# A change to a kernel

A Trainium2 kernel in raw Bass. Each change is traced through the code before it is run; then its result is given, and at the end why.

## The inputs

From the reference program:

~~~python
D_MODEL = 2048
BATCH = 1
SEQ = 256
DEPTH = 1
PLE_DIM = 256
A_HEADS = 16
A_KV_GROUPS = 4
A_REP = A_HEADS // A_KV_GROUPS
HEAD_DIM = 64
A_WIDTH = A_HEADS * HEAD_DIM
A_KV_WIDTH = A_KV_GROUPS * HEAD_DIM
CMP_LEN = 32
CMP_STRIDE = 16
CMP_RATIO = CMP_LEN // CMP_STRIDE
SEL_BLOCK = 64
SEL_TOP_N = 16
WINDOW = 512
Q_BLOCK = 128
FORCE_BONUS = 1000.0
B_WIDTH = D_MODEL // 2
B_GROUPS = 8
B_GROUP_DIM = B_WIDTH // B_GROUPS
B_CHUNK = 128
N_BRANCHES = 2
NEG = -1e30
EPS = 1e-6
IN_SPLITS = [A_WIDTH,
             6 * A_KV_WIDTH,
             3 * A_HEADS,
             A_WIDTH,
             2 * B_WIDTH,
             B_WIDTH,
             N_BRANCHES * D_MODEL]
IN_WIDTH = int(sum(IN_SPLITS))
SPLIT_IDX = [int(c) for c in np.cumsum(IN_SPLITS)[:-1]]
DEPTH_2 = 2
N_META = 16
GRID_W = 64
EPS_2 = 1e-5
N_EVEN = (DEPTH_2 + 1) // 2
N_ODD = DEPTH_2 // 2
SSD_HEAD_DIM = 64
SSD_WIDTH = D_MODEL
SSD_HEADS = SSD_WIDTH // SSD_HEAD_DIM
SSD_GROUPS = 8
SSD_STATE = 128
def setup_inputs(seed=0):
    out = dict(first_inputs(seed))
    for name, value in second_inputs(seed + 1).items():
        if name != "x":
            out[name + "_2"] = value
    return out
def setup_inputs(seed=0):
    import zlib
    import numpy as np
    out = dict(_drawn_inputs(seed))
    spreads = {}
    factors = {'cmp_pe_k': 8.0,
     'cmp_w1_k': 3.673,
     'cmp_w2_k': 3.627,
     'cmp_pe_v': 5.703,
     'ln_v_g': 7.526,
     'ln_v_b': 8.0,
     'sgu_b': 4.974,
     'e_norm_g_2': 3.155,
     'e_conv_b_2': 3.18,
     'e_ssd_norm_g_2': 4.87,
     'e_dw_b_2': 7.323,
     'e_ln_g_2': 8.0,
     'e_ln_b_2': 8.0,
     'o_norm_g_2': 8.0,
     'o_rpb_2': 8.0,
     'final_norm_g_2': 22.166,
     'e_D_2': 37.911}
    for name, (base, spread) in spreads.items():
        noise = np.random.default_rng([zlib.crc32(name.encode()), seed]).standard_normal(out[name].shape)
        drawn = base * np.exp(spread * noise) if base else spread * noise
        out[name] = __import__('jax').numpy.asarray(drawn.astype(out[name].dtype))
    for name, factor in factors.items():
        out[name] = (out[name] * factor).astype(out[name].dtype)
    return out
~~~

## The kernel

This version passes the check below. Parts that the changes do not touch are left out, as marked.

~~~python
# ... lines 1 to 4 stand in the diff
R = mybir.dt.float32r
ALU = mybir.AluOpType
ACT = mybir.ActivationFunctionType
AX = mybir.AxisListType
ds = bass.ds
P = 128
D = 2048
DT = D // P
S1 = 256
META = 16
T2 = S1 + META
HD = 64
NEG = -1e30
HEADS, GROUPS = 16, 4
CMP_LEN, CMP_STRIDE = 32, 16
NC = S1 // CMP_STRIDE - 1
# ... lines 21 to 25 left out
SH, SG, SN = 32, 8, 128
# ... lines 27 to 30 left out
C_GATE = AW + 6 * GROUPS * HD
# ... lines 32 to 45 left out
CH = 2048
# ... lines 47 to 49 left out
_STREAMS = [("kvc", 1, 4, 2), ("qa", 1, 4, 2), ("qb", 1, 4, 2), ("kvs", 1, 4, 2), ("gate", 0, 1, 1), ("kvw", 1, 4, 2), ("za", 2, 8, 4), ("uv", 4, 16, 8), ("zb", 2, 8, 4),
# ... lines 51 to 54 left out
            ("v", 4, 16, 8), ("k", 4, 16, 8), ("q", 4, 16, 8), ("z3", 4, 16, 8), ("o3", 4, 16, 8)]
class Stream:
    def __init__(self, name, its, chunks, pairs, c0, p0):
        self.name, self.its, self.chunks, self.pairs, self.c0, self.p0 = name, its, chunks, pairs, c0, p0
        self.end = c0 + chunks
        self.ppi = pairs // its if its else pairs
ST = {}
_c = _p = 0
for _n, _i, _k, _q in _STREAMS:
    ST[_n] = Stream(_n, _i, _k, _q, _c, _p)
    _c += _k
    _p += _q
CHUNKS = _c
_SPLITS = [("h1", 4), ("oa1", 4), ("ob1", 4), ("p", 1), ("merged", 4), ("x1", 4), ("h2", 4), ("ya", 4),
           ("yb", 4), ("h3", 4), ("o3", 4)]
SPL = {}
_g = 0
for _n, _k in _SPLITS:
    SPL[_n] = (_g, _k)
    _g += _k
SSD_COLS = [(0, 0, 0, T2, 0), (0, 1, P, T2, 272), (1, 0, 0, P, 416), (1, 1, 0, 2 * P, 544),
            (0, 2, 2 * P, T2, 800), (1, 2, 0, T2, 816)]
TMPC = {"gg": 0, "z2": 8}
class Lin:
    def __init__(self, it, m, a):
        self.it, self.m, self.a = it, m, a
    def __mul__(self, k):
        return Lin(self.it, self.m * k, self.a * k)
    def __add__(self, c):
# ... lines 84 to 107 stand in the diff
            return ctx.enter_context(nc.sbuf_tensor(name, shape, dt))
        sems = {}
        def S(name):
            if name not in sems:
                sems[name] = ctx.enter_context(nc.semaphore(name))
            return sems[name]
        raw = [sb(f"raw{i}", [P, CH]) for i in range(RING)]
        whi = [sb(f"whi{i}", [P, CH], R) for i in range(2)]
        wlo = [sb(f"wlo{i}", [P, CH], R) for i in range(2)]
        MH = sb("op_hi", [P, DT, T2], R)
        ML = sb("op_lo", [P, DT, T2], R)
        RES = sb("residual", [P, DT, T2])
        PC = sb("param_cols", [P, DT, NROW])
        ident = sb("ident", [P, P])
        ones = sb("ones", [P, P])
        triF = sb("tri_f", [P, P])
# ... lines 124 to 134 left out
        def ar(off, *dims):
# ... lines 136 to 138 left out
            assert off + n <= AN, (off, dims)
# ... lines 140 to 145 left out
        SQX = ar(16724, 2, 4, T2)
# ... lines 147 to 150 left out
        KSg = ar(6144, 2, GROUPS, S1)
# ... lines 152 to 167 left out
        KCD = ar(17376, GROUPS, NC)
# ... lines 169 to 208 left out
        assert q + 768 <= AN
# ... lines 210 to 247 left out
        SRC = {"kvc": (W_in, AW, 0), "qa": (W_in, 0, 0), "qb": (W_in, AW // 2, 0),
# ... lines 249 to 254 left out
               "z3": (W_oin, 3 * D, 0), "o3": (W_oout, 0, 0)}
# ... lines 256 to 262 left out
        def lo_wait(eng, c0, it, upto):
            eng.wait_ge(lo_dve, it * 4 + (c0 + upto + 1))
            eng.wait_ge(lo_pool, it * 4 + (c0 + upto + 1))
        def load_chunk(sp_eng, s, it, i, dst, src):
            c = s.c0 + i
            if not isinstance(it, int) or c + 4 * it >= RING:
                lo_wait(sp_eng, s.c0, it, i - RING)
            sp_eng.dma_start(dst, src).then_inc(landed[c % RING], 16)
        def load_stream(sp_eng, name, between=None):
            s = ST[name]
            w, col, row = SRC[name]
            per = s.chunks // s.pairs
            def body(it):
                for i in range(4):
                    r = row + 8 * (i % per)
                    at = it * (s.ppi * 256) + (col + 256 * (i // per))
                    cols = ds(at, 256) if not isinstance(at, int) else slice(at, at + 256)
# ... lines 280 to 290 stand in the diff
                return
            act.wait_ge(landed[c % RING], it * 16 + 16 * (c // RING + 1))
            if not isinstance(it, int) or c + 4 * it >= 2:
                act.wait_ge(chunk_done, it * 4 + c - 1)
            nc.scalar.activation(whi[c % 2][:, :], raw[c % RING][:, :], ACT.Copy).then_inc(hi_ready, 1)
        def split_lo(eng, s, it, i, eng_is_dve):
            c = s.c0 + i
            cut = CUT // 2 if s.name in ("xs", "bc") else CUT
            own, sem, part = (nc.vector, lo_dve, slice(0, cut)) if eng_is_dve else (nc.gpsimd, lo_pool, slice(cut, CH))
            if isinstance(it, int) and c + 4 * it >= CHUNKS:
                return
            eng.wait_ge(hi_ready, it * 4 + c + 1)
            own.tensor_tensor(wlo[c % 2][:, part], raw[c % RING][:, part], whi[c % 2][:, part].bitcast(F),
                              ALU.subtract).then_inc(sem, 1)
        def halves(eng, kind, s, it, i):
            if kind == "act":
                split_hi(eng, s, it, i)
# ... lines 308 to 325 stand in the diff
            evac(it, j, (s.p0 + j) % 2)
        def stream_side(eng, kind, name, evac=None, steps=None, per=0, extra=None):
            s = ST[name]
            def body(it):
                n = s.ppi
                for i in range(4):
                    halves(eng, kind, s, it, i + 2)
                    if (i + 1) % (4 // n) == 0 and evac is not None:
                        evacuate(eng, s, it, i, evac)
                    if extra is not None:
                        extra(it, i)
            run_loop(eng, s, body, steps, per)
        def multiply(pe, s, it, i, n, NT, off=0, tile0=0, need=None):
            cpp = s.chunks // s.pairs
            c = s.c0 + i
# ... lines 341 to 346 left out
            for k in range(8):
                t = tile0 + 8 * (i % cpp) + k
                if need is not None and n == 0 and j == 0:
                    g0, groups = SPL[need]
                    per = 8 * cpp // groups
                    if (t - tile0) % per == 0:
                        pe.wait_ge(ml_ready, g0 + (t - tile0) // per + 1)
                wh = hi8[c % 2][:, k, n * P:(n + 1) * P]
                wl = lo8[c % 2][:, k, n * P:(n + 1) * P]
                xh, xl = MH[:, t, off:off + NT], ML[:, t, off:off + NT]
                o = ps[:, b + n, 0:NT]
                nc.tensor.matmul(o, wh, xh, start=(i % cpp == 0 and k == 0), stop=False)
                nc.tensor.matmul(o, wh, xl, start=False, stop=False)
                mm = nc.tensor.matmul(o, wl, xh, start=False, stop=(i % cpp == cpp - 1 and k == 7))
            if n == 1:
                mm.then_inc(chunk_done, 1)
        def stream_pe(pe, name, NT=S1, off=0, tile0=0, need=None):
            s = ST[name]
            def body(it):
# ... lines 366 to 376 stand in the diff
            pe.wait_ge(acc_free, s.p0 - 1 + SEED)
            lo_wait(pe, c, 0, 0)
            wh = whi[c % 2][:, 0:DT * n].rearrange("p (t n) -> p t n", t=DT)
            wl = wlo[c % 2][:, 0:DT * n].rearrange("p (t n) -> p t n", t=DT)
            for i, (tok, m) in enumerate(toks):
                o = ps[0:m, 2 * (s.p0 % 2), n * i:n * i + n]
                for t in range(DT):
                    xh, xl = MH[:, t, tok:tok + m], ML[:, t, tok:tok + m]
                    nc.tensor.matmul(o, xh, wh[:, t, :], start=(t == 0), stop=False)
                    nc.tensor.matmul(o, xl, wh[:, t, :], start=False, stop=False)
                    mm = nc.tensor.matmul(o, xh, wl[:, t, :], start=False, stop=(t == DT - 1))
            mm.then_inc(chunk_done, 1)
        def pairof(par):
            return slice(2 * par, 2 * par + 2)
        def split_op_act(act, name, src, hi, per, free_at=0, only=None):
# ... lines 392 to 394 left out
            for g in range(n) if only is None else [only]:
                act.wait_ge(src_ready, g0 + g + 1)
                nc.scalar.activation(hi(g), src(g), ACT.Copy).then_inc(mh_ready, 1)
        def split_op_dve(dve, name, src, hi, lo, g):
            g0, n = SPL[name]
            dve.wait_ge(mh_ready, g0 + g + 1)
            nc.vector.tensor_tensor(lo(g), src(g), hi(g).bitcast(F), ALU.subtract).then_inc(ml_ready, 1)
# ... lines 402 to 406 left out
        def norm_act(act, name, src, NT, by_group=None):
            e = NORM[name]
            for g in range(4):
                if by_group is not None:
# ... lines 411 to 436 left out
        def apply_dve(dve, v, name, src, row, NT, off=0, dst=None):
            g0, _ = SPL[name]
            at = (lambda g: SQX[:, g % 2, :, 0:NT]) if dst is None else dst
            for g in range(5):
                if g < 4:
                    if g >= 2 and dst is None:
                        dve.wait_ge(ml_ready, g0 + g - 1)
                    for t in range(4):
                        ins = nc.vector.scalar_tensor_tensor(
                            out=at(g)[:, t, :], in0=src(g)[:, t, :], scalar=PC[:, 4 * g + t, row:row + 1],
                            in1=rstd[:, 0:NT], op0=ALU.mult, op1=ALU.mult)
                    ins.then_inc(src_ready, 1)
                if g >= 1:
                    split_op_dve(dve, name, at, op(MH, NT), op(ML, NT), g - 1)
        block = ctx.enter_context(nc.Block())
        @block.sync
        def _(sp_eng):
# ... lines 454 to 467 left out
            for n in ("kvc", "qa", "qb", "kvs"):
                load_stream(sp_eng, n)
            s = ST["gate"]
            load_chunk(sp_eng, s, 0, 0, raw[s.c0 % RING][:, 0:DT * 48].rearrange("p (t n) -> p t n", t=DT),
                       W_in[:, :, C_GATE:C_ZA])
            for n in ("kvw", "za", "uv", "zb", "merge", "upa", "upb"):
                load_stream(sp_eng, n)
            s = ST["ple"]
            for i in range(2):
                load_chunk(sp_eng, s, 0, i, raw[(s.c0 + i) % RING][:, :].rearrange("p (t n) -> p t n", t=2),
                           W_ple[:, :, 1024 * i:1024 * i + 1024])
            for n in ("out1", "pgate", "gv"):
                load_stream(sp_eng, n)
            s = ST["dt"]
            load_chunk(sp_eng, s, 0, 0, raw[s.c0 % RING][:, 0:DT * 64].rearrange("p (t n) -> p t n", t=DT),
                       W_ein[:, :, E_DT:E_ZB])
            for n in ("gg", "xs", "bc"):
                load_stream(sp_eng, n)
            sp_eng.wait_ge(S("cum_rows_ready"), 2)
            for d in range(2):
                nc.sync.dma_start(cum_dram[d * SH:(d + 1) * SH, :], CF[0:SH, d, :]).then_inc(S("cum_stored"), 16)
            sp_eng.wait_ge(S("cum_stored"), 32)
            sp_eng.wait_ge(S("tri_free"), 1)
            def load_rows(it, gg):
                G = Lin(it, 2, gg)
                for hp in range(2):
                    sp_eng.wait_ge(S("rows_used"), G * 4 + (2 * hp - 2 + SEED))
# ... lines 495 to 497 left out
            load_stream(sp_eng, "zb2", between=lambda it, i: load_rows(it, i // 2) if i % 2 else None)
            for n in ("z2", "oa", "ob", "v", "k", "q"):
                load_stream(sp_eng, n)
            def load_bias(it, i):
                G = Lin(it, 4, i)
                for e in range(2):
                    sp_eng.wait_ge(S("bias_used"), G * 2 + (e - 1 + SEED))
# ... lines 505 to 510 left out
            load_stream(sp_eng, "z3", between=load_bias)
            load_stream(sp_eng, "o3")
            for part in range(4):
                cols = slice(512 * part, 512 * part + 512)
                sp_eng.wait_ge(S("out_ready"), 2 * part + 2)
                nc.sync.dma_start(out[0].rearrange("(t p) n -> p t n", p=P)[:, :, cols], onat[:, :, cols]) \
                    .then_inc(S("out_stored"), 16)
            sp_eng.wait_ge(S("out_stored"), 4 * 16)
        @block.gpsimd
        def _(pool):
# ... lines 521 to 599 left out
                g.sync()
                g.do(nc.gpsimd.affine_select(out=m[:, 16:64], in_=m[:, 16:64], compare_op=ALU.is_ge, fill=NEG,
                                             base=7 - 16, pattern=[[-1, 48]], channel_multiplier=1))
            g.sync()
            pool.sem_inc(S("bias_used"), SEED)
            side("k")
            side("q")
            def add_mask(it, i):
                G = Lin(it, 4, i)
                for e in range(2):
                    pool.wait_ge(S(f"bias_landed_{e}"), G * 64 + 64)
                    for qt in range(2):
                        b = BIAS[:, e, qt, META:T2].rearrange("p (j c) -> p j c", j=KH)
                        ins = nc.gpsimd.tensor_tensor(b, b, MW.unsqueeze(1).to_broadcast([P, KH, GRID]), ALU.add)
                    ins.then_inc(S("bias_ready"), 1)
            s = ST["z3"]
# ... lines 616 to 625 stand in the diff
        @block.scalar
        def _(act):
            a = Steps(act, S("act_step"))
            def side(name, evac=None, **kw):
                stream_side(act, "act", name, evac, **kw)
            def one(name, chunks=1):
                for i in range(chunks):
                    halves(act, "act", ST[name], 0, i + 2)
            def tiles(dst, it, j, ppi, n=2):
                return dst[:, ds(it * (2 * ppi) + 2 * j, n), :] if not isinstance(it, int) else \
                    dst[:, 2 * ppi * it + 2 * j:2 * ppi * it + 2 * j + n, :]
            def copy_to(dst, fn, name, NT, scale=1.0):
                ppi = ST[name].ppi
                def evac(it, j, par):
                    nc.scalar.activation(tiles(dst, it, j, ppi), ps[:, pairof(par), 0:NT], fn,
                                         scale=scale).then_inc(acc_free, 1)
# ... lines 642 to 681 left out
            act.wait_ge(chunk_done, ST["gate"].end)
            nc.scalar.activation(gates[:, :, :], ps[:, 2 * (ST["gate"].p0 % 2), 0:96].rearrange("p (a n) -> p a n", a=2),
                                 ACT.Sigmoid).then_inc(acc_free, 1)
            act.wait_ge(S("vcn_ready"), 1)
            for h in range(HEADS):
                r = NC * (h % 8)
                nc.scalar.dma_start(VCB[r:r + NC, h // 8, (h % 8) * HD:(h % 8 + 1) * HD],
                                    VCN[0:NC, (h // 4) * HD:(h // 4 + 1) * HD]).then_inc(S("vcb_landed"), 16)
            act.wait_ge(S("cmp_shifted"), 1)
            nc.scalar.activation(Pc, Pc, ACT.Exp).then_inc(S("cmp_exp"), 1)
            side("kvw", copy_to(qkvT[:, 16:20], ACT.Copy, "kvw", S1))
            act.wait_ge(S("pct_psum"), 1)
            nc.scalar.activation(PcT[0:120], ps[0:120, 6, :].rearrange("p (a b n) -> p a b n", a=2, b=2),
                                 ACT.Copy).then_inc(S("pct_ready"), 1)
            for qb in range(2):
                for half in range(2):
                    act.wait_ge(S("oc_psum"), 2 * qb + half + 1)
# ... lines 699 to 705 stand in the diff
                        b = u % 2
                        act.wait_ge(S("a_negmax"), G * 8 + (u + 1))
                        act.wait_ge(S("a_ptpsum"), G * 8 + (u - 1 + SEED))
                        nc.scalar.activation(Eb[:, b, 0:P], SCb[:, b, 0:P], ACT.Exp, bias=small[:, 2 * b:2 * b + 1],
                                             accum_out=small[:, 8 + 2 * b:9 + 2 * b])
                        nc.scalar.activation(Eb[:, b, P:384], SCb[:, b, P:384], ACT.Exp, bias=small[:, 2 * b + 1:2 * b + 2],
                                             accum_out=small[:, 9 + 2 * b:10 + 2 * b]).then_inc(S("a_exp"), 1)
                        act.wait_ge(S("a_ptpsum"), G * 8 + (u + 1 + SEED))
                        act.wait_ge(S("a_pv"), G * 8 + (u - 1 + SEED))
                        nc.scalar.activation(PTb[:, b, :], ps[:, 6, 0:384], ACT.Copy).then_inc(S("a_pt"), 1)
                        if u == 3:
                            halves(act, "act", za, it, 2 * gg + 2)
                    evacuate(act, za, it, 2 * gg + 1, za_to)
                    halves(act, "act", za, it, 2 * gg + 3)
            act.wait_ge(acc_free, ST["uv"].p0 + SEED)
# ... lines 721 to 738 left out
            split_op_act(act, "oa1", op(ZA, S1, 2), op(MH, S1, 2), 4, ST["merge"].end)
# ... lines 740 to 742 left out
            split_op_act(act, "p", lambda gg: pT, lambda gg: PH, 1, ST["upb"].end)
# ... lines 744 to 749 left out
            split_op_act(act, "merged", op(GM, S1), op(MH, S1), 4, ST["ple"].end)
            side("out1")
            split_op_act(act, "x1", op(RES, S1, off=META), op(MH, S1), 4, ST["out1"].end)
# ... lines 753 to 761 left out
            split_op_act(act, "h2", lambda gg: SQX[:, gg % 2], op(MH, T2), 4, ST["pgate"].end)
# ... lines 763 to 771 left out
            side("gg", via_tmp(ACT.Sigmoid, "gg", T2))
            side("xs")
            act.wait_ge(acc_free, ST["bc"].p0 + SEED)
            def silu_xs(it, j, par):
                x = XS[:, ds(it * 4 + 2 * j, 2), :]
                nc.scalar.activation(x, x, ACT.Silu).then_inc(S("xbc_ready"), 1)
            side("bc", silu_xs)
            act.wait_ge(acc_free, ST["zb2"].p0 + SEED)
            for half in range(2):
                bc = XBC[:, 16 + 8 * half:24 + 8 * half, :]
                nc.scalar.activation(bc, bc, ACT.Silu).then_inc(S("xbc_ready"), 1)
            act.wait_ge(S("xbc_ready"), 10)
            s = ST["zb2"]
            def zb2_to(G):
                def evac(it, j, par):
# ... lines 787 to 793 stand in the diff
                    nc.scalar.activation(CS, XBC[:, ds(G + 24, 1), :].rearrange("p a n -> p (a n)"), ACT.Copy)
                    nc.scalar.activation(XST, XS[:, ds(G * 2 + 0, 2), :], ACT.Copy).then_inc(S("staged"), 1)
                    act.wait_ge(S("x_psum"), G + 1)
                    a.do(nc.scalar.activation(XNAT[:, 0:2, :], ps[:, 4, :].rearrange("p (a n) -> p a n", a=2), ACT.Copy))
                    a.do(nc.scalar.activation(XNAT[0:META, 2, :], ps[0:META, 5, 0:S1], ACT.Copy))
                    a.sync()
                    act.sem_inc(S("xnat_ready"), 1)
                    for h in range(4):
                        act.wait_ge(S("seg_ready"), G * 4 + (h + 1))
                        nc.scalar.activation(SEG[:, h % 2, 0:800], SEG[:, h % 2, 0:800], ACT.Exp)
                        nc.scalar.activation(SEG[0:META, h % 2, 800:1088], SEG[0:META, h % 2, 800:1088], ACT.Exp).then_inc(S("seg_exp"), 1)
                        if h == 2:
                            halves(act, "act", s, it, 2 * gg + 2)
                    evacuate(act, s, it, 2 * gg + 1, zb2_to(G))
                    halves(act, "act", s, it, 2 * gg + 3)
            act.wait_ge(acc_free, ST["z2"].p0 + SEED)
            nc.scalar.activation(ZB2, ZB2, ACT.Silu).then_inc(S("zb2_silu"), 1)
            act.wait_ge(S("y_used"), 2 * SG + SEED)
# ... lines 812 to 818 left out
            split_op_act(act, "ya", op(XS, T2), op(MH, T2), 4, ST["z2"].end)
# ... lines 820 to 825 left out
            act.wait_ge(chunk_done, ST["oa"].end)
# ... lines 827 to 829 left out
                    for t in range(4 * gq, 4 * gq + 4):
                        ins = nc.scalar.activation(GU[:, t, :], GU[:, t, :], ACT.Silu, bias=PC[:, t, R_LNB:R_LNB + 1])
                    ins.then_inc(S("cf_silu"), 1)
                if gq >= 1:
                    split_op_act(act, "yb", op(GU, T2), op(MH, T2), 4, only=gq - 1)
            side("ob")
            act.wait_ge(S("even_done"), 8)
            norm_act(act, "h3", op(RES, T2), T2)
            split_op_act(act, "h3", lambda gg: SQX[:, gg % 2], op(MH, T2), 4, ST["ob"].end)
            side("v", copy_to(KT, ACT.Copy, "v", T2))
            for i in range(12):
                act.wait_ge(S("vo_psum"), i + 1)
                n = P if i % 3 < 2 else META
                nc.scalar.activation(VO[0:n, i % 3, 512 * (i // 3):512 * (i // 3) + 512], ps[0:n, 4 + i % 4, :],
                                     ACT.Copy).then_inc(S("vo_ready"), 1)
# ... lines 845 to 851 stand in the diff
                        act.wait_ge(S("n_negmax"), n)
                        for qt in range(2):
                            ins = nc.scalar.activation(SO[:, e, qt, :], SO[:, e, qt, :], ACT.Exp, bias=small[:, 16 + 2 * e + qt:17 + 2 * e + qt],
                                                       accum_out=small[:, 20 + 2 * e + qt:21 + 2 * e + qt])
                        ins.then_inc(S("n_exp"), 1)
                    def pair_done(h):
                        if h % 4 == 3:
                            evacuate(act, s, it, h // 2, z3_to)
                        halves(act, "act", s, it, h // 2 + 2)
                    soft_exp(e, H + 1)
                    if e == 0 and h > 0:
                        pair_done(h - 1)
                    act.wait_ge(S("n_ptpsum"), H + (1 + SEED))
                    act.wait_ge(S("n_pv"), H + SEED)
                    nc.scalar.activation(PT1, ps[:, 6, :].rearrange("p (a n) -> p a n", a=2), ACT.Copy)
# ... lines 867 to 872 left out
            split_op_act(act, "o3", op(QO, S1), op(MH, S1), 4, ST["z3"].end)
# ... lines 874 to 877 left out
        def _(dve):
# ... lines 879 to 885 left out
            def tl(it, j, ppi=2, base=0):
                if isinstance(it, int):
# ... lines 888 to 923 left out
            for gg in range(GROUPS):
# ... lines 925 to 958 left out
            for br in range(2):
                for gg in range(GROUPS):
# ... lines 961 to 978 left out
                                       op0=ALU.mult, op1=ALU.add).then_inc(S("a_biased"), 1)
                dve.wait_ge(S("a_biased"), G * 8 + (u + 1 + SEED))
                V.tensor_reduce(small[:, 2 * b:2 * b + 1], SCb[:, b, 0:P], AX.X, ALU.max, negate=True)
                V.tensor_reduce(small[:, 2 * b + 1:2 * b + 2], SCb[:, b, P:384], AX.X, ALU.max, negate=True).then_inc(S("a_negmax"), 1)
            def attn_acc(G, u):
                b, r = u % 2, u // 2
                dve.wait_ge(S("a_exp"), G * 8 + (u + 1 + SEED))
                v.do(V.reciprocal(small[:, 12 + 2 * b:14 + 2 * b], small[:, 8 + 2 * b:10 + 2 * b]))
                v.sync()
                v.do(V.tensor_tensor(small[:, 12 + 2 * b:14 + 2 * b].unsqueeze(2), small[:, 12 + 2 * b:14 + 2 * b].unsqueeze(2),
                                     gates[:, :, ds(G * 4 + (HEADS * (1 + b) + r), 1)], ALU.mult))
                v.sync()
                dve.wait_ge(S("a_pv"), G * 8 + (u + 1 + SEED))
                for qb in range(2):
                    o = ON[:, qb, ds(G * 256 + HD * r, HD)]
# ... lines 994 to 1000 stand in the diff
                    V.tensor_scalar(KST[0:HD], KSg[0:HD, :, ds(G + 0, 1), :].rearrange("p b a n -> p b (a n)"), 1.0, None, ALU.mult)
                    attn_stage(G, 0)
                    attn_stage(G, 1)
                    attn_soft(G, 0)
                    for u in range(8):
                        if u < 7:
                            attn_soft(G, u + 1)
                        if u % 2 == 0 and 1 <= u // 2 and u // 2 < 3:
                            attn_stage(G, u // 2 + 1)
                        attn_acc(G, u)
                        if u in (3, 7):
                            halves(dve, "dve", ST["za"], it, 2 * gg + 2 + u // 4)
            side("uv")
            dve.wait_ge(S("v_sum"), 1)
            v.do(V.tensor_scalar(ms[:, 0:S1], ps[:, 4, 0:S1], 1.0 / BW, None, ALU.mult))
# ... lines 1016 to 1062 left out
            def up_b(it, j, par):
# ... lines 1064 to 1066 left out
                dve.wait_ge(acc_free, (it * 4 if not isinstance(it, int) else 4 * it) + ST["upb"].p0 + j + 1 + SEED)
                v.do(V.tensor_tensor(ga, ga, gb, ALU.add))
            side("upa", up_a)
            side("upb", up_b, steps=v, per=4)
# ... lines 1071 to 1094 left out
            side("pgate", ple_add, steps=v, per=4)
# ... lines 1096 to 1107 left out
            def times(dst, name, NT, per=2, base=0):
# ... lines 1109 to 1118 left out
            dve.wait_ge(chunk_done, ST["dt"].end)
# ... lines 1120 to 1163 left out
            def conv5(name, half):
                def evac(it, j, par):
# ... lines 1166 to 1171 left out
                    for tap in (0, 1, 3, 4):
                        d = tap - 2
                        lo, hi = max(0, -d), T2 - max(0, d)
                        for k in range(2):
                            last = tap == 4 and k == 1
                            v.sync(0 if last else 1)
                            ins = V.scalar_tensor_tensor(out=o[k][:, lo:hi], in0=x[k][:, lo + d:hi + d], scalar=col(k, R_CW + 2 * tap + half),
                                                         in1=o[k][:, lo:hi], op0=ALU.mult, op1=ALU.add)
# ... lines 1180 to 1184 left out
            def conv31(tile, part):
# ... lines 1186 to 1197 left out
                for n in range(cuts[part], cuts[part + 1]):
                    d = taps[n] - mid
                    lo, hi = max(0, -d), T2 - max(0, d)
                    v.sync(1)
                    v.do(V.scalar_tensor_tensor(out=ACC[:, n % 2, lo:hi], in0=x[:, lo + d:hi + d], scalar=w(taps[n]), in1=ACC[:, n % 2, lo:hi],
# ... lines 1203 to 1211 left out
            side("xs", conv5("xs", 0), steps=v, per=18 + 34, extra=conv_tile(0))
# ... lines 1213 to 1217 left out
            side("bc", conv5("bc", 1), steps=v, per=18 + 34, extra=conv_tile(4))
# ... lines 1219 to 1221 left out
            def seg(G, h):
# ... lines 1223 to 1225 left out
                for i, (d, st, lo, hi, at) in enumerate(SSD_COLS):
                    n = P if st < 2 else META
                    ins = V.tensor_scalar(SEG[0:n, b, at:at + hi - lo], ROWS[0:n, hp, d, h % 2, lo:hi],
                                          cN[0:n, st, ds(G * 4 + (SH * d + h), 1)], 0.0, ALU.subtract, ALU.min)
                ins.then_inc(S("seg_ready"), 1)
            def weigh(G, h, cols=SSD_COLS):
                b = h % 2
                if cols[0] == SSD_COLS[0]:
                    dve.wait_ge(S("seg_exp"), G * 4 + (h + 1))
                    dve.sem_inc(S("rows_used"), 1)
                for i, (d, st, lo, hi, at) in enumerate(cols):
                    n = P if st < 2 else META
                    sg = SEG[0:n, b, at:at + hi - lo]
                    ins = V.scalar_tensor_tensor(out=sg, in0=sg, scalar=dtN[0:n, st, ds(G * 4 + (SH * d + h), 1)],
                                                 in1=CBM[0:n, at:at + hi - lo], op0=ALU.mult, op1=ALU.mult)
                if cols[-1] == SSD_COLS[-1]:
                    ins.then_inc(S("w_ready"), 1)
            def y_tile(G, k):
                dve.wait_ge(S("y_psum"), G * 4 + (2 * k + 2 + SEED))
                t = ds(G * 2 + k, 1)
                xt = XS[:, t, :].rearrange("p a n -> p (a n)")
# ... lines 1247 to 1253 stand in the diff
                    seg(G, 1)
                    def masked_cb(cols):
                        for d, st, lo, hi, at in cols:
                            n = P if st < 2 else META
                            dlo, dn = P * st, n
                            src = ps[0:n, (6, 7, 5)[st], :]
                            m = (triF, triB)[d]
                            if hi - lo > dn:
                                rest = (lo + dn, hi) if d == 0 else (lo, dlo)
                                V.tensor_copy(CBM[0:n, at + rest[0] - lo:at + rest[1] - lo], src[:, rest[0]:rest[1]])
                            v.do(V.tensor_tensor(CBM[0:n, at + dlo - lo:at + dlo - lo + dn], src[:, dlo:dlo + dn], m[0:n, 0:dn], ALU.mult))
                        v.sync()
                    dve.wait_ge(S("cb_psum"), G * 2 + 1)
                    masked_cb(SSD_COLS[0:4])
                    weigh(G, 0, SSD_COLS[0:4])
# ... lines 1269 to 1280 left out
            dve.wait_ge(S("y_used"), 2 * SG + SEED)
            V.memset(TAB[0:SH], 0.0).then_inc(S("tab_zeroed"), 1)
            side("z2", times(XS, "z2", T2), steps=v, per=34, extra=conv_tile(8))
            norm_dve(dve, v, "ya", T2, EPS2)
            apply_dve(dve, v, "ya", op(XS, T2), R_SSD, T2, dst=op(XS, T2))
            side("oa", add_res(T2), steps=v, per=34, extra=conv_tile(12))
# ... lines 1287 to 1325 left out
                dve.wait_ge(S("bias_ready"), H + 1)
                dve.wait_ge(S("n_ptpsum"), H + (SEED - 1))
                V.tensor_tensor(SO[:, e], BIAS[:, e], ps[:, 4:6, 0:T2], ALU.add).then_inc(S("bias_used"), 1)
                dve.wait_ge(S("bias_used"), H + (1 + SEED))
                V.tensor_reduce(small[:, 16 + 2 * e:18 + 2 * e], SO[:, e], AX.X, ALU.max, negate=True).then_inc(S("n_negmax"), 1)
            def acc(it, h):
                e, H, G = h % 2, Lin(it, 8, h), Lin(it, 4, h // 2)
                dve.wait_ge(S("n_exp"), H + 1)
                v.do(V.reciprocal(small[:, 24 + 2 * e:26 + 2 * e], small[:, 20 + 2 * e:22 + 2 * e]))
                v.sync()
                dve.wait_ge(S("n_pv"), H + (1 + SEED))
                for qt in range(2):
                    o = QO[:, ds(G + 0, 1), P * qt + HD * e:P * qt + HD * e + HD].rearrange("p a n -> p (a n)")
                    ins = V.tensor_scalar(o, ps[:, 7, S1 + 128 * e + HD * qt:S1 + 128 * e + HD * qt + HD], small[:, 24 + 2 * e + qt:25 + 2 * e + qt],
                                          None, ALU.mult)
# ... lines 1341 to 1347 stand in the diff
                for h in range(8):
                    if h < 7:
                        soft(it, h + 1)
                    if h < 6:
                        stage(it, h + 2)
                    acc(it, h)
                    if h % 2 == 1:
                        halves(dve, "dve", ST["z3"], it, h // 2 + 2)
            for i in range(8):
                dve.wait_ge(S("oT3_psum"), i + 1)
                dve.wait_ge(S("z3_silu"), i // 2 + 1)
                V.tensor_tensor(QO[:, 2 * i:2 * i + 2, :], KT[:, 2 * i:2 * i + 2, 0:S1], ps[:, 4 + i % 4, :].rearrange("p (a n) -> p a n", a=2),
                                ALU.mult).then_inc(S("oT3_ready"), 1)
            dve.wait_ge(S("oT3_ready"), 8)
            dve.sem_inc(src_ready, 4)
# ... lines 1363 to 1375 left out
        def _(pe):
# ... lines 1377 to 1415 left out
            for qb in range(2):
                for h in range(HEADS):
                    o = HD * (h % 2)
                    at = (HEADS // 2 * qb + h // 2) * NC
                    mm = T.matmul(ps[:, 6 if h % 2 else 7, at:at + NC],
# ... lines 1421 to 1456 left out
                    n = P * (qb + 1)
                    mm = T.matmul(ps[:, 4 + b, P * qb:P * qb + n], QSg[0:HD, r % 2, P * qb:P * qb + P],
                                  KST[0:HD, b, 0:n], start=True, stop=True)
                mm.then_inc(S("a_scores"), 1)
            def a_rest(G, u):
                b = u % 2
                pe.wait_ge(S("a_exp"), G * 8 + (u + 1 + SEED))
                pe.wait_ge(S("a_pt"), G * 8 + (u + SEED))
                for k in range(3):
                    mm = T.transpose(ps[:, 6, P * k:P * k + P], Eb[:, b, P * k:P * k + P], ident[:, :])
                mm.then_inc(S("a_ptpsum"), 1)
                pe.wait_ge(S("a_pt"), G * 8 + (u + 1 + SEED))
                pe.wait_ge(S("a_acc"), G * 8 + (u + SEED))
                for o, blocks in ((0, [(0, 0)]), (HD, [(1, 0), (2, 1)])):
                    for k, (blk, tt) in enumerate(blocks):
# ... lines 1472 to 1478 stand in the diff
                    for u in range(8):
                        if u < 7:
                            a_scores(G, u + 1)
                        if u % 2 == 0:
                            multiply(pe, ST["za"], it, 2 * gg + u // 4, u // 2 % 2, S1)
                        a_rest(G, u)
            pe.wait_ge(S("a_acc"), 2 * HEADS + SEED)
            stream_pe(pe, "uv")
            pe.wait_ge(acc_free, ST["zb"].p0 + SEED)
            for t in range(8):
                mm = T.matmul(ps[:, 4, 0:S1], ones[:, :], Vv[:, t, :], start=(t == 0), stop=(t == 7))
            mm.then_inc(S("v_sum"), 1)
            pe.wait_ge(S("ws_landed"), 16)
            for i in range(2):
                for k in range(4):
# ... lines 1494 to 1553 left out
            norm_pe(pe, "h2", T2)
            stream_pe(pe, "gv", NT=T2, need="h2")
            natural(pe, "dt", [(0, P), (P, P), (2 * P, META)], 2 * SH)
            stream_pe(pe, "gg", NT=T2)
            pe.wait_ge(S("a_nat_ready"), 1)
            for d in range(2):
                for i in range(3):
                    n = P if i < 2 else META
                    mm = T.matmul(ps[0:SH, 4 + d, 0:T2], aN[0:n, i, SH * d:SH * d + SH], TRI[0:n, d, i, :], start=(i == 0), stop=(i == 2))
                mm.then_inc(S("cum_psum"), 1)
            stream_pe(pe, "xs", NT=T2)
            pe.wait_ge(S("cum_rows_ready"), 2)
            for d in range(2):
                for i in range(3):
                    n = P if i < 2 else META
                    mm = T.transpose(ps[0:n, 6, 64 * i + SH * d:64 * i + SH * d + SH], CF[0:SH, d, P * i:P * i + n], ident[0:SH, 0:SH])
# ... lines 1570 to 1576 stand in the diff
                    pe.wait_ge(S("staged"), G + 1)
                    def cb(i):
                        n = P if i < 2 else META
                        return T.matmul(ps[0:n, (6, 7, 5)[i], 0:T2], BS[:, P * i:P * i + n], CS, start=True, stop=True)
                    cb(0)
                    cb(1).then_inc(S("cb_psum"), 1)
                    pe.wait_ge(S("y_used"), G * 2 + SEED)
                    for i in range(3):
                        n = P if i < 2 else META
                        for k in range(2):
                            o = ps[0:n, 4, 256 * i + P * k:256 * i + P * k + P] if i < 2 else ps[0:n, 5, P * k:P * k + P]
                            mm = T.transpose(o, XST[:, k, P * i:P * i + n], ident[:, :])
                    mm.then_inc(S("x_psum"), 1)
                    pe.wait_ge(S("xnat_ready"), G + 1)
                    cb(2).then_inc(S("cb_psum"), 1)
                    for h in range(4):
# ... lines 1593 to 1596 left out
                        for i, (d, st, lo, hi, at) in enumerate(SSD_COLS):
                            n = P if st < 2 else META
                            mm = T.matmul(ps[o:o + HD, 4 + h // 2, lo:hi], XNAT[0:n, st, HD * h:HD * h + HD], SEG[0:n, h % 2, at:at + hi - lo],
# ... lines 1600 to 1623 left out
            pe.wait_ge(acc_free, ST["z3"].p0 + SEED)
# ... lines 1625 to 1634 left out
                pe.wait_ge(S("n_pt"), H + SEED)
                pe.wait_ge(S("n_acc"), H + SEED)
                for qt in range(2):
                    for kt in range(3):
                        n = P if kt < 2 else META
                        o = ps[0:n, 6, S1 * kt + P * qt:S1 * kt + P * qt + P] if kt < 2 else ps[0:n, 7, P * qt:P * qt + P]
                        mm = T.transpose(o, SO[:, e, qt, P * kt:P * kt + n], ident[:, :])
                mm.then_inc(S("n_ptpsum"), 1)
            def n_sums(it, h):
                e, H, G = h % 2, Lin(it, 8, h), Lin(it, 4, h // 2)
                pe.wait_ge(S("n_pt"), H + (1 + SEED))
                for qt in range(2):
                    for kt in range(3):
                        n = P if kt < 2 else META
                        w = PT1[:, kt, P * qt:P * qt + P] if kt < 2 else PT2[0:META, P * qt:P * qt + P]
                        at = S1 + 128 * e + HD * qt
# ... lines 1651 to 1657 stand in the diff
                        n_scores(it, h + 1)
                    n_transposes(it, h)
                    multiply(pe, ST["z3"], it, h // 2, h % 2, S1, off=META)
                    n_sums(it, h)
            pe.wait_ge(S("n_acc"), SH + SEED)
            for i in range(8):
                if i >= 4:
                    pe.wait_ge(S("oT3_ready"), i - 3)
                for k in range(2):
                    for qt in range(2):
                        mm = T.transpose(ps[:, 4 + i % 4, 256 * k + P * qt:256 * k + P * qt + P], QO[:, 2 * i + k, P * qt:P * qt + P], ident[:, :])
                mm.then_inc(S("oT3_psum"), 1)
            stream_pe(pe, "o3", NT=S1, need="o3")
            norm_pe(pe, "fin2", S1)
            for i in range(8):
                pe.wait_ge(S("xf_ready"), 4 * (i // 2) + 4)
# ... lines 1674 to 1683 left out
def kernel(**inputs):
    import numpy as np
    import concourse.bacc as bacc
    from concourse.bass_utils import run_bass_kernel_spmd
# ... lines 1688 to 1697 left out
~~~

## The check

Each version is built for the chip and then run in the instruction-level simulator with its race detector on. The run must end, and the outputs must be finite and agree with the reference within bounds. A version can fail by a data race, a semaphore race, a deadlock, NaN or inf, wrong values, a read of memory that it has not written, or a refusal by the build. The simulator fills memory that was never written with NaN and refuses most reads of bytes that still belong to an earlier tile.

## Change 1, to the kernel above

~~~diff
--- before.py
+++ after.py
@@ -1,4 +1,4 @@
-from contextlib import ExitStack, contextmanager
+from contextlib import ExitStack
 import concourse.bass as bass
 from concourse import mybir
 F = mybir.dt.float32
@@ -84,24 +84,12 @@
         return self.it * self.m + (self.a + c)
 class Steps:
     def __init__(self, eng, sem):
-        self.eng, self.sem, self.n, self.it, self.per = eng, sem, 0, None, 0
+        self.eng, self.sem, self.n = eng, sem, 0
     def do(self, ins):
         ins.then_inc(self.sem, 1)
         self.n += 1
     def sync(self, back=0):
-        at = self.n - back
-        if self.it is not None:
-            at = self.it * self.per + (self.n - back - self.lo * self.per)
-        self.eng.wait_ge(self.sem, at)
-    @contextmanager
-    def loop(self, lo, hi, per):
-        start = self.n
-        with self.eng.Fori(lo, hi) as it:
-            self.it, self.per, self.lo = it, per, lo
-            yield it
-            assert self.n - start == per, f"{self.n - start} steps in an iteration"
-        self.it = None
-        self.n = start + per * (hi - lo)
+        self.eng.wait_ge(self.sem, self.n - back)
 def build(nc, A, out):
     with ExitStack() as ctx:
         def sb(name, shape, dt=F):
@@ -280,11 +268,8 @@
                     load_chunk(sp_eng, s, it, i, wide[(s.c0 + i) % RING], w[:, r:r + 8, cols])
                     if between is not None:
                         between(it, i)
-            if s.its == 1:
-                body(0)
-            else:
-                with sp_eng.Fori(0, s.its) as it:
-                    body(it)
+            for it in range(s.its):
+                body(it)
         def split_hi(act, s, it, i):
             c = s.c0 + i
             if isinstance(it, int) and c + 4 * it >= CHUNKS:
@@ -308,18 +293,8 @@
             else:
                 split_lo(eng, s, it, i, kind == "dve")
         def run_loop(eng, s, body, steps=None, per=0):
-            if s.its == 1:
-                body(0)
-                return
-            hi = s.its - 1 if s.end == CHUNKS else s.its
-            if steps is None:
-                with eng.Fori(0, hi) as it:
-                    body(it)
-            else:
-                with steps.loop(0, hi, per) as it:
-                    body(it)
-            if hi < s.its:
-                body(hi)
+            for it in range(s.its):
+                body(it)
         def evacuate(eng, s, it, i, evac):
             j = (i + 1) // (4 // s.ppi) - 1
             eng.wait_ge(chunk_done, it * 4 + s.c0 + i + 1)
@@ -366,11 +341,8 @@
                 for i in range(4):
                     for n in range(2):
                         multiply(pe, s, it, i, n, NT, off, tile0, need)
-            if s.its == 1:
-                body(0)
-            else:
-                with pe.Fori(0, s.its) as it:
-                    body(it)
+            for it in range(s.its):
+                body(it)
         def natural(pe, name, toks, n):
             s = ST[name]
             c = s.c0
@@ -616,10 +588,10 @@
             add_mask(0, 0)
             def body(it):
                 for i in range(4):
-                    if not (isinstance(it, int) and i == 3):
+                    if 4 * it + i + 1 < 4 * s.its:
                         add_mask(it, i + 1)
                     halves(pool, "pool", s, it, i + 2)
-            with pool.Fori(0, s.its - 1) as it:
+            for it in range(s.its - 1):
                 body(it)
             body(s.its - 1)
             side("o3")
@@ -699,7 +671,7 @@
                     nc.scalar.activation(ON[:, qb, 512 * half:512 * half + 512], ps[:, 4 + half, :],
                                          ACT.Copy).then_inc(S("oc_ready"), 1)
             za, za_to = ST["za"], copy_to(ZA, ACT.Copy, "za", S1)
-            with act.Fori(0, GROUPS // 2) as it:
+            for it in range(GROUPS // 2):
                 for gg in range(2):
                     G = Lin(it, 2, gg)
                     for u in range(8):
@@ -787,7 +759,7 @@
                     dst = ZB2.rearrange("p (h i) n -> p i h n", h=2)[:, ds(G + 0, 1)].rearrange("p a h n -> p (a h) n")
                     nc.scalar.activation(dst, ps[:, pairof(par), 0:T2], ACT.Copy).then_inc(acc_free, 1)
                 return evac
-            with a.loop(0, SG // 2, 2 * 2) as it:
+            for it in range(SG // 2):
                 for gg in range(2):
                     G = Lin(it, 2, gg)
                     nc.scalar.activation(BS, XBC[:, ds(G + 16, 1), :].rearrange("p a n -> p (a n)"), ACT.Copy)
@@ -845,7 +817,7 @@
             side("k", copy_to(KT, ACT.Copy, "k", T2))
             side("q", copy_to(QO, ACT.Copy, "q", S1, scale=HD ** -0.5))
             s, z3_to = ST["z3"], copy_to(KT[:, :, 0:S1], ACT.Copy, "z3", S1)
-            with act.Fori(0, s.its) as it:
+            for it in range(s.its):
                 for h in range(8):
                     H, e = Lin(it, 8, h), h % 2
                     def soft_exp(e, n):
@@ -994,7 +966,7 @@
                     ins = V.scalar_tensor_tensor(out=o, in0=ps[:, 7, HD * qb:HD * qb + HD],
                                                  scalar=small[:, 12 + 2 * b + qb:13 + 2 * b + qb], in1=o, op0=ALU.mult, op1=ALU.add)
                 ins.then_inc(S("a_acc"), 1)
-            with v.loop(0, GROUPS // 2, 32) as it:
+            for it in range(GROUPS // 2):
                 for gg in range(2):
                     G = Lin(it, 2, gg)
                     dve.wait_ge(S("a_scores"), G * 8 + SEED)
@@ -1247,7 +1219,7 @@
                 V.scalar_tensor_tensor(out=xt, in0=xt, scalar=Dcol[:, t], in1=ps[:, 4 + k, 0:T2],
                                        op0=ALU.mult, op1=ALU.add).then_inc(S("y_used"), 1)
             dve.wait_ge(S("xbc_ready"), 10)
-            with v.loop(0, SG // 2, 2 * 6) as it:
+            for it in range(SG // 2):
                 for gg in range(2):
                     G = Lin(it, 2, gg)
                     seg(G, 0)
@@ -1341,7 +1313,7 @@
                     if qt == 0:
                         v.do(ins)
                 ins.then_inc(S("n_acc"), 1)
-            with v.loop(0, ST["z3"].its, 16) as it:
+            for it in range(ST["z3"].its):
                 stage(it, 0)
                 stage(it, 1)
                 soft(it, 0)
@@ -1472,7 +1444,7 @@
                         mm = T.matmul(ps[:, 7, o:o + HD], PTb[:, b, P * blk:P * blk + P], Vn[:, b, tt, ds(G * HD + 0, HD)],
                                       start=(k == 0), stop=(k == len(blocks) - 1))
                 mm.then_inc(S("a_pv"), 1)
-            with pe.Fori(0, GROUPS // 2) as it:
+            for it in range(GROUPS // 2):
                 for gg in range(2):
                     G = Lin(it, 2, gg)
                     a_scores(G, 0)
@@ -1570,7 +1542,7 @@
             mm.then_inc(S("cn_psum"), 1)
             stream_pe(pe, "bc", NT=T2)
             s = ST["zb2"]
-            with pe.Fori(0, SG // 2) as it:
+            for it in range(SG // 2):
                 for gg in range(2):
                     G = Lin(it, 2, gg)
                     multiply(pe, s, it, 2 * gg, 0, T2)
@@ -1651,7 +1623,7 @@
                         mm = T.matmul(ps[:, 7, at:at + HD], w, VO[0:n, kt, ds(G * P + HD * e, HD)],
                                       start=(kt == 0), stop=(kt == 2))
                 mm.then_inc(S("n_pv"), 1)
-            with pe.Fori(0, ST["z3"].its) as it:
+            for it in range(ST["z3"].its):
                 n_scores(it, 0)
                 for h in range(8):
                     if h < 7:
~~~

### Trace

1. Hunks in order.
- Import: `contextmanager` goes.
- `Steps`: `loop`, `it`, `per` and `lo` go; `sync` waits for `self.n - back` on the step semaphore.
- `load_stream`: Python loop over `s.its` (`raw` slots, `landed`, `lo_dve`, `lo_pool`).
- `run_loop`: Python loop over all of `s.its`, steps or not, with no peeled last trip.
- `stream_pe`: Python loop (`chunk_done`, PSUM pairs).
- Pool z3: the guard becomes `4 * it + i + 1 < 4 * s.its`, and the loop is plain (`bias_landed_*`, `bias_ready`, BIAS).
- Activation: the za, zb2 and z3 loops become plain.
- Vector: the attention, SSD and z3 loops become plain.
- PE: the attention, SSD and z3 loops become plain.
No shape, buffer, bank or tag is altered.

2. Does `Lin` still work with an integer `it`? `__mul__` gives `Lin(self.it, self.m * k, self.a * k)`, and `__add__` gives `self.it * self.m + (self.a + c)`. In the SSD loop, `G = Lin(1, 2, 1)` gives `G * 4 + (h + 1)` = 8 + 4 + h + 1 = 13 + h, the count for group 3. In z3, `Lin(3, 8, 7)` plus 1 is 32. Every use printed ends in `+`, for instance `H + SEED` and `ds(G + 0, 1)`, so an integer always reaches `wait_ge` or `ds`. No raw `Lin` is left over.

3. Step counts. Old form in a loop: `it * per + (n - back - lo * per)`, with `n` running on from the value `start` at entry, where every loop has `lo` 0. So trip `it` waited for `start + it*per + local - back`. New form: `n` grows by `per` each trip, as the old assertion required, so trip 1 of the Vector attention loop (per 32) waits for `start + 32 + local - back`. Its trip 0 and the code after it also agree, since the old exit set `start + per * (hi - lo)`. For the SSD Activation loop, per is 4: two `a.do` per group, two groups, four trips, 16 in all, the same total. The counts match.

4. `run_loop` on the last stream. Is a chunk past the end now split? For o3 the old code ran trips 0 to 2 in the loop and called `body(3)` separately with an integer. Now trip 3 is still an integer. `halves(..., i + 2)` with i = 2 and 3 has `c + 4*it` = `s.c0 + 16` and `+17`; o3 ends the list, so `CHUNKS` = c0 + 16, and both `split_hi` and `split_lo` return at `>= CHUNKS`. In trips 0 to 2 the largest is c0 + 8 + 5 = c0 + 13, so nothing is skipped early. For z3 the largest is c0 + 17, below c0 + 32. Early streams cannot reach the bound either.

5. Integer branches newly taken in mid-stream. `load_chunk` waits only if `c + 4 * it >= RING`, which holds for any stream of several trips: five earlier streams of four chunks come first. The value of RING is left out; `landed` is waited on at `it * 16 + 16 * (c // RING + 1)`, which grows by one landing per four chunks, so RING is 4, and uv at 25 chunks or later is well past it. The wait is `it*4 + c0 + i - RING + 1`, identical in value. `split_hi` waits for `chunk_done` at `it*4 + c - 1` under `c + 4*it >= 2`, again true. Nothing is dropped.

6. Slices. `load_stream`: `at = it * (s.ppi * 256) + (col + 256 * (i // per))`. For uv, ppi = 2, trip 3, i = 3, per = 2: col + 1536 + 256, through col + 2048, the last of eight pairs' columns. `tiles` in integer form is `2*ppi*it + 2*j`, against `it*(2*ppi) + 2*j` in dynamic form. At z3 trip 3, j = 1: 12 + 2 = 14, tiles 14 and 15 of 16. The body of `tl` is partly left out, as are the lambdas near `conv_tile`; `tl` already had an integer branch, and nothing printed contradicts it. `up_b` waits at `4 * it + ...`, where upb's trip stride is evidently unchanged.

7. Bounds at the last trip, now as fixed addresses. `gates` index 4*3 + 32 + 3 = 47 of 48. `cN` index 28 + 32 + 3 = 63 of 64. XBC index 7 + 24 = 31. VO column 15*128 + 64 + 64 = 2048. All inside. The printed operands at dynamic offsets are fp32, whose integer offsets are four-byte aligned, so the fixed-address alignment rule in the Trainium skill's "SBUF — State Buffer" has nothing to refuse.

8. Pool guard. Trip 0, i = 3: 4 < 16, `add_mask(0, 4)` gives head pair 4 and waits for `G * 64 + 64` = 320. Trip 2, i = 3: 12 < 16, `add_mask(2, 4)` is pair 12. `body(3)`: i = 2 gives 15 < 16, pair 15; i = 3 gives 16 < 16, false. The old code also made sixteen pairs. Had the old guard stayed, integer trips would have lost pairs 4, 8 and 12 and hung; the rewritten condition closes that.

9. Did a loop's back edge order anything? Fori here belongs to a single engine, and a branch is sequencer work. The Trainium skill's "PSUM — Partial Sum Buffer" says the sequencer waits only for dispatch of earlier instructions, not completion. So no completion order is lost by its removal. In za and zb2 the seam from gg = 1 to the next trip has the same code as the seam from gg = 0 to gg = 1: `attn_stage(G, 0)`, `seg(G, 0)` and the BS and CS copies. Those crossings existed inside one trip already and keep their waits.

10. The z3 seam is different: after `acc(it, 7)`, Vector does `stage(it + 1, 0)`, `stage(it + 1, 1)` and `soft(it + 1, 0)`. `soft` writes SO of e = 0 after `n_ptpsum >= H + (SEED - 1)`. With H = 8 that is SEED + 7, so head 6's transposes, the previous readers of that half, are done. `small[:, 16:18]` was read by head 6's exponent, which `acc` waited on through `n_exp`. PE's `n_transposes` waits for `n_pt` and `n_acc` at H + SEED, so bank 6 is free. The waits inside `stage` are left out, but their values are unchanged.

11. Names and structure. The closures `soft_exp`, `pair_done`, `zb2_to(G)` and `masked_cb` are used inside the trip that makes them, so an integer loop variable is not captured late. `steps` and `per` stay as accepted, unused arguments. `contextmanager` was used only at the removed method among printed lines. Every printed `v.loop` and `a.loop` is replaced; a call left in an omitted line would stop the build, but none shows.

12. Size. About 48 matmuls a chunk over some 320 chunks gives some fifteen thousand matmuls written out. The Trainium skill does not say of any limit on program length; SBUF use does not grow.

13. Weighing: every wait value, address and step count equals its looped counterpart. The riskiest place is the z3 seam on Vector, closed by `dve.wait_ge(S("n_ptpsum"), H + (SEED - 1))`, with the pool guard next. What remains is omitted lines and program length. The forecast is that the version passes.

Verdict before the run: it passes the check (chance of passing: 91 in 100).

### Result

The version passed the check. It also gave the right result on a Trainium2 chip.

## Why change 1 passed

A near version deadlocked:

~~~text
DeadlockException: Deadlock detected!
simulate(): machine quiescent with 29 timeline(s) still parked — deadlock:
  core 0 I-1102: parked on SemWait { wait: SyncWait { sync_type: semaphore, id: 125, ant_name: Some("bias_used"), wait_mode: sem_ge_imm, wait_value: Some(12), wait_reg: None }, receive_overhead_ns: 0 }
  core 0 I-2052: parked on SemWait { wait: SyncWait { sync_type: semaphore, id: 126, ant_name: Some("bias_landed_0"), wait_mode: sem_ge_imm, wait_value: Some(384), wait_reg: None }, receive_overhead_ns: 35 }
[cut]
~~~

From that version to this one:

~~~diff
--- before.py
+++ after.py
@@ -589,5 +589,5 @@
             def body(it):
                 for i in range(4):
-                    if not (isinstance(it, int) and i == 3):
+                    if 4 * it + i + 1 < 4 * s.its:
                         add_mask(it, i + 1)
                     halves(pool, "pool", s, it, i + 2)
~~~

The riskiest edit is the Pool guard for z3. With `for it in range(s.its - 1)` every `it` is an integer, so the near version's `not (isinstance(it, int) and i == 3)` skips the last mask of every trip, not only of the final one.

There Pool masks pairs 0 to 3, skips pair 4, and in trip 1 calls `add_mask(1, 1)`, pair 5, which waits for `G * 64 + 64` = 384. That is the `bias_landed_0` wait in the message. Pairs 0 to 3 give `bias_ready` 8 increments, while Vector's head 8 needs `H + 1` = 9, so `bias_used` stops at SEED + 8. The sync engine's load of head 10 (pair 5, e = 0) waits for `G * 2 + (e - 1 + SEED)` = SEED + 9. The message's 12 fits if SEED is 3, a value not printed. Pool needs pair 5's bias, its load needs Vector, and Vector needs pair 4's mask: a closed cycle.

The rule comes from the code: each pair needs its own mask. `4 * it + i + 1 < 4 * s.its` supplies pairs 4, 8 and 12 and omits only the non-existent pair 16. Elsewhere the wait values and addresses printed are those of the looped form, and the waits, not the loop edges, carry the ordering.

The trace in hindsight. Step 8 decided it: it ran the new guard at the trip seams and foresaw that the old one would lose pairs 4, 8 and 12 and hang. The near version stops already at the first of these, pair 4. Step 5 inferred RING as 4 from the `landed` count; steps 6, 10 and 11 rested partly on left-out lines (`tl`, `stage`, any remaining loop call), and step 6 called upb's stride "evidently unchanged". The passing build and runs settle the doubts about a leftover loop call and about program length in step 12, the latter on the chip too.

To carry over. When device loops are unrolled into Python loops, look for every `isinstance(it, int)` test that used to mark the peeled last trip, and count the handshakes it guards across each trip seam.
